# A change to a kernel

A Trainium2 kernel in Tile for eight cores. Each change is traced through the code before it is run; then its result is given, and at the end why.

## The inputs

From the reference program:

~~~python
D_MODEL = 1024
BATCH = 1
SEQ = 2048
DEPTH = 1
DEC_BATCH = 1
DEC_SEQ = 256
PAST_LEN = 128
MIX_WIDTH = D_MODEL
FNET_WIDTH = D_MODEL // 2
FNET_GROUPS = 4
FNET_GROUP_DIM = FNET_WIDTH // FNET_GROUPS
RET_WIDTH = MIX_WIDTH - FNET_WIDTH
RET_HEADS = 4
RET_HEAD_DIM = RET_WIDTH // RET_HEADS
D_FF = 4 * D_MODEL
CHUNK = 128
ROPE_BASE = 10000.0
EPS = 1e-6
N_MOD = 6
IN_WIDTH = FNET_WIDTH + 4 * RET_WIDTH
SPLITS = (FNET_WIDTH, FNET_WIDTH + RET_WIDTH, FNET_WIDTH + 2 * RET_WIDTH, FNET_WIDTH + 3 * RET_WIDTH)
DECAY_OFFSET_FWD = 0.0
DECAY_OFFSET_BWD = 0.5
kernel_name = "hymba_fnet_retnet_adaln_encoder"
_drawn_inputs = setup_float32
def setup_float32(seed: int = 0) -> dict:
    key = jax.random.key(0)
    ks = jax.random.split(key, 16)
    f32 = jnp.float32
    nrm = lambda k, shape, s: jax.random.normal(k, shape, f32) * s
    return {
        "x_prompt": nrm(ks[0], (BATCH, SEQ, D_MODEL), 1.0),
        "x_sample": nrm(ks[1], (DEC_BATCH, DEC_SEQ, D_MODEL), 1.0),
        "c_prompt": nrm(ks[2], (BATCH, D_MODEL), 1.0),
        "c_sample": nrm(ks[3], (DEC_BATCH, D_MODEL), 1.0),
        "ada_w": nrm(ks[4], (DEPTH, D_MODEL, N_MOD * D_MODEL), 0.5 * D_MODEL ** -0.5),
        "ada_b": nrm(ks[5], (DEPTH, N_MOD * D_MODEL), 0.02),
        "norm_mix": 1.0 + nrm(ks[6], (DEPTH, D_MODEL), 0.02),
        "w_in": nrm(ks[7], (DEPTH, D_MODEL, IN_WIDTH), D_MODEL ** -0.5),
        "w_fnet": nrm(ks[8], (DEPTH, FNET_GROUPS, FNET_GROUP_DIM, FNET_GROUP_DIM), FNET_GROUP_DIM ** -0.5),
        "w_out": nrm(ks[9], (DEPTH, MIX_WIDTH, D_MODEL), MIX_WIDTH ** -0.5),
        "norm_mlp": 1.0 + nrm(ks[10], (DEPTH, D_MODEL), 0.02),
        "w_mlp_in": nrm(ks[11], (DEPTH, D_MODEL, D_FF), D_MODEL ** -0.5),
        "w_mlp_out": nrm(ks[12], (DEPTH, D_FF, D_MODEL), D_FF ** -0.5),
        "norm_final": 1.0 + nrm(ks[13], (D_MODEL,), 0.02),
    }
def setup_float32(seed=0):
    import zlib
    import numpy as np
    out = dict(_drawn_inputs(seed))
    spreads = {}
    factors = {'norm_mix': 8.0, 'norm_mlp': 6.355, 'norm_final': 2.75}
    for name, (base, spread) in spreads.items():
        noise = np.random.default_rng([zlib.crc32(name.encode()), seed]).standard_normal(out[name].shape)
        drawn = base * np.exp(spread * noise) if base else spread * noise
        out[name] = __import__('jax').numpy.asarray(drawn.astype(out[name].dtype))
    for name, factor in factors.items():
        out[name] = (out[name] * factor).astype(out[name].dtype)
    return out
def setup_inputs():
    return {k: jnp.asarray(v).astype(jnp.bfloat16) for k, v in setup_float32(0).items()}
~~~

## The kernel

This version passes the check below. Parts that the changes do not touch are left out, as marked.

~~~python
import math
import numpy as np
import ml_dtypes
import concourse.bass as bass
import concourse.tile as tile
from concourse import mybir
from concourse.libnrt import PhysicalAddress, get_dma_mask_from_physical, logical_to_physical_core_id
BF = mybir.dt.bfloat16
F32 = mybir.dt.float32
ACT = mybir.ActivationFunctionType
ALU = mybir.AluOpType
AX = mybir.AxisListType
SP_, SS_ = 2048, 256
D = 1024
EPS = 1e-6
GROUPS = [list(range(8))]
_AX8 = ("core_a", "core_b", "hbm")
def input_shard_spec():
    return {
        "x_sample": (None, _AX8, None),
    }
def _bf(a):
    return np.ascontiguousarray(np.asarray(a, np.float32)).astype(ml_dtypes.bfloat16)
def _tables():
    T = {}
# ... lines 26 to 47 left out
    def rot(pos):
        ang = pos[..., None] * inv
        c, s = np.cos(ang), np.sin(ang)
        return np.stack([np.concatenate([c, c], -1), np.concatenate([-s, s], -1)], -2)
# ... lines 52 to 82 left out
def kernel(tc, ins, outs):
    nc = tc.nc
    T = {k: nc.inline_tensor(v, name="tab_" + k) for k, v in _tables().items()}
    V, S, G, PE = nc.vector, nc.scalar, nc.gpsimd, nc.tensor
    MULT, ADD, SUB = ALU.mult, ALU.add, ALU.subtract
    DEP = mybir.DependencyInfo(mybir.DependencyClass.Sync, mybir.DependencyReason.DATA)
    SCHED = mybir.DependencyInfo(mybir.DependencyClass.NoSync, mybir.DependencyReason.SCHED_ONLY)
    triggers = []
    def exchange(pairs, stream, after=None, **pat):
        outs_ = [o for o, _ in pairs]
        with tc.collective(replica_groups=GROUPS, shared_outs=outs_, sems=1, stream=stream) as cc:
            (recv,) = cc.sems
            inc = 0
            for o, i in pairs:
                inc += cc.remote_dma_broadcast_einops(o, i, remote_sem=recv, **pat)
                if after is not None:
                    tc.add_manual_dep(cc.last_trigger.ins, after.ins.name, DEP)
                if triggers:
                    tc.add_manual_dep(cc.last_trigger.ins, triggers[-1].ins.name, SCHED)
                triggers.append(cc.last_trigger)
            cc.wait_inc(recv, inc, acquire=outs_)
    def route(arm, rank):
        mine = arm.logical % 8
        node = arm.node_id_4
        me = logical_to_physical_core_id(arm.logical, node)
        peer = logical_to_physical_core_id(arm.logical - mine + rank, node)
        pa = PhysicalAddress.from_phys(peer, node_id=node)
        return pa.pnc, pa.rid, get_dma_mask_from_physical(me, peer)
# ... lines 111 to 129 left out
    def load(out, in_, after=None, lag=2):
        d = nc.sync.dma_start(out=out, in_=in_)
        if after is not None:
            tc.add_manual_dep(d.ins, after.ins.name, DEP)
        if len(bulk) >= lag:
            tc.add_manual_dep(d.ins, bulk[-lag].ins.name, DEP)
        bulk.append(d)
        return d
    ORD = {mybir.EngineType.PE, mybir.EngineType.DVE, mybir.EngineType.Activation, mybir.EngineType.SP}
    with (tc.sbuf_pool(name="A", bufs=1) as A, tc.psum_pool(name="ps", bufs=1) as PSP,
          tc.manual_schedule(engines=ORD)):
        def mm(shape=(128, 512), dt=F32):
            return PSP.tile(list(shape), dt, name="mm", tag="mm", bufs=5)
        def trp(shape):
            return PSP.tile(list(shape), BF, name="tr", tag="tr", bufs=2)
        def small(shape):
            return PSP.tile(list(shape), F32, name="sm", tag="sm", bufs=1)
        def sb(name, shape, dt=BF, tag=None, bufs=1):
            return A.tile(list(shape), dt, name=name, tag=tag or name, bufs=bufs)
        def ring(name, shape=(128, 8, 512)):
            return A.tile(list(shape), BF, name=name, tag="w", bufs=11)
        def sl(name):
            return T[name][bass.ds(pid, 1)].squeeze(0)
        adaw = ins["ada_w"][0].rearrange("(k p) n -> p k n", p=128)
        winv = ins["w_in"][0].rearrange("(k p) n -> p k n", p=128)
        adaA = sb("adaA", (128, 8, 256))
        craw = sb("craw", (16, 128))
        xp = sb("xp", (128, 2, 1024), tag="xp")
        xsm = sb("xsm", (32, 1024), tag="xsm")
        identb = sb("identb", (128, 128))
        S.preload_act_table_set("silu_and_others")
        win = [None] * 5
        win[0] = ring("win0")
        S.dma_start(out=win[0][:, 0:8:4, :], in_=winv[:, 0:8:4, 0:512])
        S.dma_start(out=craw[0:8, :], in_=ins["c_prompt"][0].rearrange("(k p) -> k p", p=128))
        S.dma_start(out=craw[8:16, :], in_=ins["c_sample"][0].rearrange("(k p) -> k p", p=128))
        graw = sb("graw", (56, 128))
        graw2 = sb("graw2", (16, 128))
        pid = nc.sync.partition_id()
        G.memset(identb[:], 0.0)
        G.affine_select(out=identb[:], in_=identb[:], compare_op=ALU.not_equal, fill=1.0, base=0,
                        pattern=[[-1, 128]], channel_multiplier=1)
        nc.sync.dma_start(out=adaA[:], in_=adaw[:, :, bass.ds(pid * 256, 256)])
        nc.sync.dma_start(out=xp[:, 0, :], in_=ins["x_prompt"][0][bass.ds(pid * 128, 128), :])
        nc.sync.dma_start(out=xp[:, 1, :], in_=ins["x_prompt"][0][bass.ds(pid * -128 + 1920, 128), :])
        nc.sync.dma_start(out=graw[8:56, :], in_=ins["ada_b"][0].rearrange("(k p) -> k p", p=128))
        nc.sync.dma_start(out=graw[0:8, :], in_=ins["norm_mix"][0].rearrange("(k p) -> k p", p=128))
        nc.sync.dma_start(out=xsm[:], in_=ins["x_sample"][0])
        load(win[0][:, 1:8:4, :], winv[:, 1:8:4, 0:512])
        eps = sb("eps", (128, 1), F32)
        V.memset(eps[:], EPS)
        onesb = sb("onesb", (128, 512))
        V.memset(onesb[:], 1.0)
        cT = sb("cT", (128, 8, 32))
        V.memset(cT[:], 0.0)
        ssq = sb("ssq", (128, 5), F32)
        V.memset(ssq[:], 1.0)
        def warm(n, tag="mm", bufs=5):
            pw = PSP.tile([128, 512], F32, name="pw", tag=tag, bufs=bufs)
            for _ in range(n):
                PE.matmul(pw[:], lhsT=onesb[:, 0:128], rhs=onesb[:], start=True, stop=True)
        warm(8)
        csil = sb("csil", (16, 128))
        junk = sb("junk", (128, 1024), tag="rsq", bufs=2)
        S.activation(csil[:], craw[:], ACT.Silu)
        S.preload_act_table_set("natural_log_exp_and_others")
        pc = trp([128, 16])
        PE.transpose(pc[:], csil[:], identb[0:16, 0:16])
        V.tensor_copy(cT[:, :, 0:2], pc[:].rearrange("p (c k) -> p k c", c=2))
        def mods_mm(wt, Q, nm):
            pm = small([128, 128])
            for k in range(8):
                for q in range(Q):
                    PE.matmul(pm[q * 32:(q + 1) * 32, :], lhsT=cT[:, k, :], rhs=wt[:, k, q * 128:(q + 1) * 128],
                              start=(k == 0), stop=(k == 7), skip_group_check=True)
            mo = sb("mo" + nm, (128, 128))
            last = (S.copy if nm == "B" else V.tensor_copy)(mo[0:32 * Q], pm[0:32 * Q])
            mg = sb("mg" + nm, (Q, 2, 8, 128), tag="st" if nm == "A" else "adaA")
            exchange([(mg[:, c], mo[c:32 * Q:32, :]) for c in range(2)], "m" + nm, repeat="R q f -> S q R f")
            return mg, last
        def mods_t(mg, Q, bT, nm):
            pt = trp([128, 8, 2, Q])
            for r in range(8):
                for c in range(2):
                    PE.transpose(pt[:, r, c, :], mg[:, c, r, :], identb[0:Q, 0:Q])
            mt = sb("mt" + nm, (128, 8 * Q, 2), F32)
            for c in range(2):
                V.tensor_tensor(mt[:, :, c].rearrange("p (r q) -> p r q", r=8), pt[:, :, c, :],
                                bT.rearrange("p (r q) -> p r q", r=8), ADD)
            return mt
        xT = sb("xT", (128, 8, 288))
        hT = sb("hT", (128, 8, 288))
        dg = sb("dg", (128, 2, 128), tag="rt1", bufs=2)
        xns = sb("xns", (32, 1024), tag="xns")
        rawT = []
        def raw_t(t):
            pt = PSP.tile([128, 8, 128], BF, name="rawt", tag="sm", bufs=1) if t else mm((128, 8, 128), BF)
            for k in range(8):
                PE.transpose(pt[:, k, :], xp[:, t, k * 128:(k + 1) * 128], identb[:])
            rawT.append(pt)
        junk2 = sb("junk2", (128, 1024), tag="rsq", bufs=2)
        bia = sb("bia", (128, 2), F32)
        lnv = sb("lnv", (128, 3), F32)
        rstd = sb("rstd", (128, 3), F32)
        def rst(t, P=128):
            S.activation(lnv[0:P, t:t + 1], ssq[0:P, t:t + 1], ACT.Ln, bias=eps[0:P, :], scale=1.0 / D)
            S.activation(rstd[0:P, t:t + 1], lnv[0:P, t:t + 1], ACT.Exp, scale=-0.5)
        mgA, moA = mods_mm(adaA, 2, "A")
        gT = sb("gT", (128, 72), F32)
        for a in (2, 3):
            load(win[0][:, a:8:4, :], winv[:, a:8:4, 0:512], after=moA, lag=9)
        raw_t(0)
        xt_ = [mm((128, 2, 2, 128)) for _ in range(4)]
        warm(2, "tr", 2)
        pg = trp((128, 56))
        PE.transpose(pg[:], graw[:], identb[0:56, 0:56])
        for t in range(2):
            V.scalar_tensor_tensor(junk2[:, 0:512], xp[:, t, 0:512], 1.0, xp[:, t, 0:512], MULT, MULT,
                                   accum_out=ssq[:, t:t + 1])
            S.activation(junk[:, 512:1024], xp[:, t, 512:1024], ACT.Square, accum_out=ssq[:, 3 + t:4 + t])
            S.activation(bia[:, t:t + 1], ssq[:, 3 + t:4 + t], ACT.Identity, bias=eps[:], scale=1.0 / D)
        for t in range(2):
            S.activation(lnv[:, t:t + 1], ssq[:, t:t + 1], ACT.Ln, bias=bia[:, t:t + 1], scale=1.0 / D)
        S.activation(rstd[:, 0:2], lnv[:, 0:2], ACT.Exp, scale=-0.5)
        V.tensor_copy(gT[:, 0:56], pg[:])
        raw_t(1)
        S.copy(xT[:, :, 0:128], rawT[0][:])
        mtA = mods_t(mgA, 2, gT[:, 8:24], "A")
        for t in range(2):
            V.tensor_scalar(dg[:, t, :], identb[:], rstd[:, t:t + 1], None, MULT)
        warm(1, "tr", 2)
        G1 = sb("G1", (128, 8, 2), F32)
        V.scalar_tensor_tensor(G1[:], mtA[:, 8:16, :], 1.0, gT[:, 0:8].unsqueeze(2).to_broadcast([128, 8, 2]), ADD, MULT)
        for b in (0, 2, 1, 3):
            for t in range(2):
                for k in range(2):
                    f0 = (2 * b + k) * 128
                    PE.matmul(xt_[b][:, k, t, :], lhsT=xp[:, t, f0:f0 + 128], rhs=dg[:, t, :], start=True, stop=True)
        def mod1(eng, dst, src, k, c):
            if eng is S:
                S.activation(dst, src, ACT.Identity, bias=mtA[:, k, c:c + 1], scale=G1[:, k, c:c + 1])
            else:
                V.tensor_scalar(dst, src, G1[:, k, c:c + 1], mtA[:, k, c:c + 1], MULT, ADD)
        for k in (0, 4, 1, 5, 2, 6, 3, 7):
            mod1(S if k >= 4 else V, hT[:, k, 0:256], xt_[k // 2][:, k % 2].rearrange("p t i -> p (t i)"), k, 0)
        S.activation(junk[0:32, :], xsm[:], ACT.Square, accum_out=ssq[0:32, 2:3])
        rst(2, 32)
        V.tensor_scalar(xns[:], xsm[:], rstd[0:32, 2:3], None, MULT)
        win1a = []
        def loadw(i, lag=2):
            win[i] = ring(f"win{i}")
            for a in range(2):
                d = load(win[i][:, a * 4:a * 4 + 4, :], winv[:, a * 4:a * 4 + 4, i * 512:(i + 1) * 512],
                         lag=lag if a == 0 else 2)
                if i == 1:
                    win1a.append(d)
        def cst(name, shape, dt=BF, src=None):
            t = sb("c_" + name, shape, dt)
            nc.sync.dma_start(out=t[:], in_=src if src is not None else T[name][:])
            return t
        loadw(2, 4)
        rot = cst("rot", (128, 2, 2, 128), src=sl("rot"))
        rots = cst("rots", (32, 2, 128), src=sl("rots"))
        zeta = cst("zeta", (128, 2, 2, 4), src=sl("zeta"))
        nc.sync.dma_start(out=graw2[0:8, :], in_=ins["norm_mlp"][0].rearrange("(k p) -> k p", p=128))
        nc.sync.dma_start(out=graw2[8:16, :], in_=ins["norm_final"][:].rearrange("(k p) -> k p", p=128))
        zetaf = sb("zetaf", (128, 8), F32)
        V.tensor_copy(zetaf[:].rearrange("p (t h) -> p t h", t=2), zeta[:, :, 1, :])
        loadw(3)
        gam = cst("gam", (128, 1), F32, src=sl("gam"))
        loadw(1)
        cs = cst("cs", (128, 2, 128))
        wf = cst("wf", (128, 4, 128), src=ins["w_fnet"][0].rearrange("g c d -> c g d"))
        loadw(4)
        dft_ = ring("dft", (128, 4096))
        load(dft_[:, 0:1584], sl("dft"))
        dfte = dft_[:, 0:528].rearrange("p (a c f) -> p a c f", a=2, c=4)
        dfto = dft_[:, 528:1584].rearrange("p (c a f) -> p c a f", c=8, a=2)
        mxt = ring("mxt", (128, 4096))
        load(mxt[:, 0:512], T["mask"][:].rearrange("p h i -> p (h i)"))
        load(mxt[:, 512:2560], sl("xi"), lag=3)
        mask = mxt[:, 0:512].rearrange("p (h i) -> p h i", h=4)
        xi = mxt[:, 512:2560].rearrange("p (a h i) -> p a h i", a=2, h=4)
        dfts = cst("dfts", (128, 2, 64), src=sl("dfts"))
        masks = cst("masks", (128, 256), src=sl("masks"))
        adaB = ring("adaB", (128, 8, 512))
        for a in range(2):
            load(adaB[:, a * 4:a * 4 + 4, :], adaw[:, a * 4:a * 4 + 4, bass.ds(pid * 512 + 2048, 512)])
        woutv = ins["w_out"][0].rearrange("(k p) n -> p k n", p=128)
        wout, wout_loads = [], []
        for i in range(2):
            wout.append(ring(f"wout{i}"))
            for a in range(2):
                wout_loads.append((wout[i][:, a * 4:a * 4 + 4, :], woutv[:, a * 4:a * 4 + 4, i * 512:(i + 1) * 512]))
        u = sb("u", (128, 2, 2, 256))
        kr = sb("kr", (128, 2, 512))
        qr = sb("qr", (128, 2, 512), tag="xns")
        v = sb("v", (128, 2, 512), tag="xsm")
        sp = sb("sp", (32, 4, 512))
        def proj(i, t):
            ps = mm()
            for j, k in enumerate((0, 4, 1, 5, 2, 6, 3, 7)):
                PE.matmul(ps[:], lhsT=hT[:, k, t * 128:(t + 1) * 128], rhs=win[i][:, k, :],
                          start=(j == 0), stop=(j == 7))
            return ps
        def rotary(dst, src, cosb, sina, sinb, P, nm, E=V, ops=None):
            t1 = sb("rt1" + nm, (P, 4, 128), tag="rt1", bufs=2)
            t2 = sb("rt2" + nm, (P, 4, 2, 64), tag="rt2", bufs=2)
            s4 = src.rearrange("p (h z d) -> p h z d", h=4, z=2)
            todo = [
                (t1[:], src.rearrange("p (h d) -> p h d", h=4), cosb.unsqueeze(1).to_broadcast([P, 4, 128]), MULT),
                (t2[:, :, 0, :], s4[:, :, 1, :], sina.unsqueeze(1).to_broadcast([P, 4, 64]), MULT),
                (t2[:, :, 1, :], s4[:, :, 0, :], sinb.unsqueeze(1).to_broadcast([P, 4, 64]), MULT),
                (dst, t1[:].rearrange("p h d -> p (h d)"), t2[:].rearrange("p h z d -> p (h z d)"), ADD)]
            for args in todo:
                if ops is None:
                    E.tensor_tensor(*args)
                else:
                    ops.append(lambda args=args: E.tensor_tensor(*args))
        ug = sb("ug", (128, 2, 8, 2, 256), tag="big")
        S.copy(u[:, :, 0, :], proj(0, 0)[:].rearrange("p (z f) -> p z f", z=2))
        S.copy(u[:, :, 1, :], proj(0, 1)[:].rearrange("p (z f) -> p z f", z=2))
        pt2 = trp([128, 8, 32])
        for k in range(8):
            PE.transpose(pt2[:, k, :], xns[:, k * 128:(k + 1) * 128], identb[0:32, 0:32])
        exchange([(ug[:, 0], u[:, 0])], "u0", repeat="R p t f -> S p R t f")
        exchange([(ug[:, 1], u[:, 1])], "u1", after=win1a[0], repeat="R p t f -> S p R t f")
        ue = sb("ue", (128, 2, 8, 256))
        ulo = [ug[:, z, :, 0, :] for z in range(2)]
        uhi = [ug[:, z, 7::-1, 1, :] for z in range(2)]
        def ue_op(z):
            V.tensor_tensor(ue[:, z], ulo[z], uhi[z], ADD)
        uee = [ug[:, z, 0:4, 1, :] for z in range(2)]
        ueo = [ue[:, z, 0:4, :] for z in range(2)]
        def uo_op(z):
            V.tensor_tensor(ulo[z], ulo[z], uhi[z], SUB)
            for c in (0, 2):
                G.tensor_tensor(uee[z][:, c:c + 2], ue[:, z, c:c + 2], ue[:, z, 4 + c:6 + c], ADD)
            for c in (0, 2):
                G.tensor_tensor(ueo[z][:, c:c + 2], ue[:, z, c:c + 2], ue[:, z, 4 + c:6 + c], SUB)
        for k in range(8):
            mod1(V, hT[:, k, 256:288], pt2[:, k, :], k, 1)
        for t in range(2):
            raw = sb(f"rawk{t}", (128, 512), tag="raw", bufs=2)
            S.copy(raw[:], proj(2, t)[:])
            rotary(kr[:, t, :], raw[:], rot[:, t, 0, :], rot[:, t, 1, 0:64], rot[:, t, 1, 64:128], 128, f"k{t}")
            if t == 1:
                S.copy(xT[:, :, 128:256], rawT[1][:])
        pt = trp([128, 8, 32])
        for k in range(8):
            PE.transpose(pt[:, k, :], xsm[:, k * 128:(k + 1) * 128], identb[0:32, 0:32])
# ... lines 381 to 398 left out
        def rotary_ops(t):
            ops = []
            rotary(qr[:, t, :], rawq[t][:], rot[:, t, 0, :], rot[:, t, 1, 0:64], rot[:, t, 1, 64:128], 128, f"q{t}",
                   ops=ops)
            return ops
        def rotary_q(t):
            for op in rotary_ops(t):
                op()
        def qk_t(src):
            pt = trp([128, 4, 2, 128])
            for t in range(2):
                for h in range(4):
                    PE.transpose(pt[:, h, t, :], src[:, t, h * 128:(h + 1) * 128], identb[:])
            return pt
# ... lines 413 to 420 left out
        st = sb("st", (128, 8, 2, 2, 64))
# ... lines 422 to 461 left out
        def sample_t():
            pt = trp([128, 4, 2, 128])
            for jc in range(2):
                for h in range(4):
                    PE.transpose(pt[:, h, jc, :], sgv[:, jc, 1, h * 128:(h + 1) * 128], identb[:])
            S.copy(kTs[:], pt[:])
            pt = trp([128, 4, 32])
            for h in range(4):
                PE.transpose(pt[:, h, :], sp[:, 3, h * 128:(h + 1) * 128], identb[0:32, 0:32])
            S.copy(qTs[:], pt[:])
        cdw = sb("cdw", (128, 3, 4, 128))
        pcd = []
        for i in range(2):
            pcd.append(mm())
            PE.matmul(pcd[i][:], lhsT=cs[:, i, :], rhs=wf[:].rearrange("c g d -> c (g d)"), start=True, stop=True)
        S.preload_act_table_set("silu_and_others")
        pid_a = nc.partition_id(engines=[mybir.EngineType.SP, mybir.EngineType.Activation])
        sgl = sb("sgl", (128, 4, 288))
        for m in range(4):
            ps = mm()
            for k in range(8):
                PE.matmul(ps[:, 0:288], lhsT=win[4][:, k, m * 128:(m + 1) * 128], rhs=hT[:, k, :],
                          start=(k == 0), stop=(k == 7))
            S.activation(sgl[:, m, :], ps[:, 0:288], ACT.Silu)
            if m < 2:
                S.copy(cdw[:, m].rearrange("p g d -> p (g d)"), pcd[m][:])
            if m == 2:
                pqt = qk_t(qr)
                S.copy(qT[:].rearrange("p h (t i) -> p h t i", t=2), pqt[:])
            if m == 2:
                S.activation(cdw[:, 2].rearrange("p g d -> p (g d)"), pcd[1][:], ACT.Copy, scale=-1.0)
        S.preload_act_table_set("natural_log_exp_and_others")
        for i, (o, src) in enumerate(wout_loads):
            load(o, src, after=scan_op if i == 0 else None)
        wmiv = ins["w_mlp_in"][0].rearrange("(k p) n -> p k n", p=128)
        wmov = ins["w_mlp_out"][0].rearrange("(k p) n -> p k n", p=128)
        wmi, wmo = [], []
        for i in range(8):
            wmi.append(ring(f"wmi{i}"))
            load(wmi[i][:], wmiv[:, :, i * 512:(i + 1) * 512])
        for i in range(8):
            wmo.append(ring(f"wmo{i}", (128, 4, 1024)))
            load(wmo[i][:], wmov[:, i * 4:(i + 1) * 4, :])
        mixT = sb("mixT", (128, 8, 288))
        qx = sb("qx", (128, 2, 4, 256), tag="xp")
        for dr in range(2):
            (G if dr else V).tensor_tensor(qx[:, dr], qT[:], xi[:, dr], MULT)
        def rnorm_a(ps, P, nm):
            sq = sb("rsq" + nm, (P, 512), F32, tag="rsq", bufs=2)
            S.activation(sq[:], ps[0:P, :], ACT.Square)
            s1 = sb("rs1" + nm, (P, 4), F32, tag="rs1", bufs=3)
            V.tensor_reduce(s1[:], sq[:].rearrange("p (h e) -> p h e", h=4), AX.X, ADD)
            return ps, P, nm, s1
        def rnorm_b(st_):
            ps, P, nm, s1 = st_
            s2 = sb("rs2" + nm, (P, 4), F32, tag="rs2", bufs=3)
            S.activation(s2[:], s1[:], ACT.Ln, bias=eps[0:P, :], scale=1.0 / 128)
            s3 = sb("rs3" + nm, (P, 4), F32, tag="rs3", bufs=3)
            S.activation(s3[:], s2[:], ACT.Exp, scale=-0.5)
            rn = sb("rn" + nm, (P, 4, 128), tag="rn", bufs=3)
            V.tensor_tensor(rn[:], ps[0:P, :].rearrange("p (h e) -> p h e", h=4),
                            s3[:].unsqueeze(2).to_broadcast([P, 4, 128]), MULT)
            return rn
        PQ = sb("PQ", (128, 2304))
        PQ0, PQ1 = (PQ[:, t * 1024:t * 1024 + 1024].rearrange("p (g z k) -> p g z k", g=4, z=2) for t in range(2))
        PQs = PQ[:, 2048:2304].rearrange("p (g z k) -> p g z k", g=4, z=2)
        def fnet_half(ps, g, par):
            z, f0 = g // 2, g % 2 * 128
            blocks = ps[:, 0:264].rearrange("p (a f) -> p a f", a=4)
            if par:
                for c in range(8):
                    PE.matmul(blocks[:, 1::2, :], lhsT=ulo[z][:, c, f0:f0 + 128], rhs=dfto[:, c],
                              start=(c == 0), stop=(c == 7))
            else:
                for a, src in enumerate((uee, ueo)):
                    for c in range(4):
                        PE.matmul(blocks[:, 2 * a, :], lhsT=src[z][:, c, f0:f0 + 128], rhs=dfte[:, a, c],
                                  start=(c == 0), stop=(c == 3))
        def fnet_evac(ps, g):
            f = ps[:, 0:264].rearrange("p (a z m) -> p z m a", a=4, z=2)
            S.copy(PQ0[:, g].rearrange("p z (m a) -> p z m a", a=4), f[:, :, 0:32, :])
            base = ps[:, 0:264]
            dst = PQ1[:, g].rearrange("p z (n a) -> p z n a", a=4)
            src = bass.AP(base.tensor, base.offset + 229, [list(base.ap[0]), [33, 2], [-1, 32], [-66, 3]])
            V.tensor_copy(dst[:, :, :, 1:4], src)
            src = bass.AP(base.tensor, base.offset + 32, [list(base.ap[0]), [33, 2], [-1, 32]])
            V.tensor_copy(dst[:, :, :, 0], src)
        def fnet_dft(g):
            ps = mm()
            fnet_half(ps, g, 0)
            fnet_half(ps, g, 1)
            fnet_evac(ps, g)
        def fnet_sample():
            ps = mm((128, 4, 2, 32))
            for g in range(4):
                for jc in range(2):
                    PE.matmul(ps[:, g].rearrange("p z k -> p (z k)"), lhsT=sgv[:, jc, 0, g * 128:(g + 1) * 128],
                              rhs=dfts[:, jc, :], start=(jc == 0), stop=(jc == 1))
            S.copy(PQs, ps[:])
        def fnet_w(g):
            ps = mm()
            for lo, hi, src, w in ((0, 128, PQ0, 1), (128, 256, PQ1, 2), (256, 288, PQs, 1)):
                for z in range(2):
                    PE.matmul(ps[:, lo:hi], lhsT=cdw[:, w if z else 0, g, :], rhs=src[:, g, z, :],
                              start=(z == 0), stop=(z == 1))
            S.copy(mixT[:, g, :], ps[:, 0:288])
        sT = sb("sT", (128, 2, 4, 128), tag="u")
        for t in range(2):
            ps = mm((128, 4, 128))
            for h in range(4):
                PE.matmul(ps[:, h, :], lhsT=kT[:, h, t, :], rhs=qT[:, h, t * 128:(t + 1) * 128], start=True, stop=True)
            V.tensor_tensor(sT[:, t], ps[:], mask, MULT)
        def uo_half(g):
            fnet_half(psf[g], g, 1)
            fnet_evac(psf[g], g)
        psf = []
        for g in range(3):
            psf.append(mm())
            fnet_half(psf[g], g, 0)
        sample_t()
        for g in range(3):
            uo_half(g)
        pss = PSP.tile([128, 2, 4, 32], F32, name="pss", tag="tr", bufs=2)
        for jc in range(2):
            for h in range(4):
                PE.matmul(pss[:, jc, h, :], lhsT=kTs[:, h, jc, :], rhs=qTs[:, h, :], start=True, stop=True)
        sTs = sb("sTs", (128, 2, 4, 32))
        V.tensor_tensor(sTs[:], pss[:], masks[:].rearrange("p (a h i) -> p a h i", a=2, h=4), MULT)
        mgB, _ = mods_mm(adaB, 4, "B")
        rns = []
        for t in range(2):
            ps = mm()
            for h in range(4):
                PE.matmul(ps[:, h * 128:(h + 1) * 128], lhsT=sT[:, t, h, :],
                          rhs=v[:, t, h * 128:(h + 1) * 128], start=(h == 0), stop=False, skip_group_check=True)
            for h in range(4):
                for dr in range(2):
                    PE.matmul(ps[:, h * 128:(h + 1) * 128], lhsT=qx[:, dr, h, t * 128:(t + 1) * 128],
                              rhs=pst[:, 2 * h:2 * h + 2, t ^ dr, dr, :], start=False, stop=(dr == 1),
                              skip_group_check=True)
            rns.append(rnorm_a(ps, 128, f"p{t}"))
        rn0 = rnorm_b(rns[0])
        def rn_t(rn, P, lo):
            pt = trp([128, 4, P])
            for h in range(4):
                PE.transpose(pt[:, h, :], rn[:, h, :], identb[0:P, 0:P])
            V.tensor_tensor(mixT[:, 4:8, lo:lo + P], pt[:], sgl[:, :, lo:lo + P], MULT)
        ps = mm()
        for h in range(4):
            for jc in range(2):
                PE.matmul(ps[0:32, h * 128:(h + 1) * 128], lhsT=sTs[:, jc, h, :],
                          rhs=sgv[:, jc, 2, h * 128:(h + 1) * 128], start=(jc == 0), stop=(jc == 1))
        fnet_sample()
        rn1 = rnorm_b(rns[1])
        fnet_dft(3)
        fnet_w(0)
        rn_t(rn0, 128, 0)
        rss = rnorm_a(ps, 32, "s")
        fnet_w(1)
        rn_t(rn1, 128, 128)
        for g in range(2, 4):
            fnet_w(g)
        mtB = mods_t(mgB, 4, gT[:, 24:56], "B")
        gt1, sh2, gt2 = mtB[:, 0:8], mtB[:, 8:16], mtB[:, 24:32]
        G2 = sb("G2", (128, 8, 2), F32)
        V.scalar_tensor_tensor(G2[:], mtB[:, 16:24, :], 1.0, gT[:, 56:64].unsqueeze(2).to_broadcast([128, 8, 2]), ADD, MULT)
        rn2 = rnorm_b(rss)
        gdiag = sb("gdiag", (128, 8, 128), tag="u")
        def parts(lo, hi):
            if lo < 256:
                yield lo, min(hi, 256), 0
            if hi > 256:
                yield max(lo, 256), hi, 1
        def resid(dst, ps, base, gate, m, lo, hi):
            for a, b, c in parts(lo, hi):
                V.scalar_tensor_tensor(dst[:, m, a:b], ps[:, a - lo:b - lo], gate[:, m, c:c + 1], base[:, m, a:b],
                                       MULT, ADD)
        x1T = sb("x1T", (128, 8, 288), tag="hT")
        x2T = sb("x2T", (128, 8, 288), tag="PQ")
        h2T = sb("h2T", (128, 8, 288), tag="ue")
        aT = sb("aT", (128, 32, 288), tag="big")
# ... lines 643 to 645 left out
        def flush(n=99):
            for _ in range(min(n, len(fill))):
                fill.pop(0)()
        def w_out(lo, hi, first=None):
            n = hi - lo
            box, sqs = [], []
            pre = {}
            def some(m, js):
                if m not in pre:
                    pre[m] = mm()
                for j in js:
                    k = korder[j]
                    PE.matmul(pre[m][:, 0:n], lhsT=wout[m // 4][:, k, (m % 4) * 128:(m % 4 + 1) * 128],
                              rhs=mixT[:, k, lo:hi], start=(j == 0), stop=(j == 7))
            for m in range(8):
                some(m, range(8))
                if first and m == 4:
                    first()
                ps = pre[m]
                flush(({1: 2, 2: 1, 3: 2, 4: 2, 5: 2, 6: 2, 7: 2} if lo else {6: 1}).get(m, 0))
                resid(x1T, ps, xT, gt1, m, lo, hi)
                sq = sb(f"sq{lo}{m}", (128, n), tag="sq", bufs=6)
                sqs.append(sq)
                if lo:
                    G.tensor_tensor(sq[:], x1T[:, m, lo:hi], x1T[:, m, lo:hi], MULT)
                else:
                    S.activation(sq[:], x1T[:, m, lo:hi], ACT.Square)
                    for i in range(m - 2, m - 1 if m < 7 else 8):
                        if i > 0 and i % 4:
                            acc = sqs[i // 4 * 4]
                            V.tensor_tensor(acc[:], acc[:], sqs[i][:], ADD)
                def stat(sq=sq if lo else sqs[m // 4 * 4], m=m):
                    if not box:
                        box.append(small([128, n]))
                    PE.matmul(box[0][:], lhsT=onesb[:, 0:128], rhs=sq[:], start=(m == (0 if lo else 3)), stop=(m == 7))
                if lo or m % 4 == 3:
                    fill.append(stat)
            def norm():
                ln = sb(f"ln{lo}", (128, n), F32, tag="ln", bufs=2)
                S.activation(ln[:], box[0][:], ACT.Ln, bias=eps[:], scale=1.0 / D)
                rs = sb(f"rs{lo}", (128, n), tag="rs", bufs=2)
                S.activation(rs[:], ln[:], ACT.Exp, scale=-0.5)
                tmp = sb(f"tmp{lo}", (128, 8, n), tag="s4a")
                box.append(tmp)
                V.tensor_tensor(tmp[:], x1T[:, :, lo:hi], rs[:].unsqueeze(1).to_broadcast([128, 8, n]), MULT)
            def mod(k):
                for a, b, c in parts(lo, hi):
                    if lo == 0 and k % 4 != 2:
                        S.activation(h2T[:, k, a:b], box[1][:, k, a - lo:b - lo], ACT.Identity,
                                     bias=sh2[:, k, c:c + 1], scale=G2[:, k, c:c + 1])
                    else:
                        (G if c else V).tensor_scalar(h2T[:, k, a:b], box[1][:, k, a - lo:b - lo], G2[:, k, c:c + 1],
                                        sh2[:, k, c:c + 1], MULT, ADD)
            fill.append(norm)
            for k in range(8):
                fill.append(lambda k=k: mod(k))
        def mlp_in(lo, hi, m0, m1):
            n = hi - lo
            for m in range(m0, m1):
                ps = mm()
                for k in range(8):
                    PE.matmul(ps[:, 0:n], lhsT=wmi[m // 4][:, k, (m % 4) * 128:(m % 4 + 1) * 128],
                              rhs=h2T[:, k, lo:hi], start=(k == 0), stop=(k == 7))
                rl = sb(f"rl{lo}{m}", (128, n), tag="rl", bufs=3)
                S.activation(rl[:], ps[:, 0:n], ACT.Relu)
                V.tensor_tensor(aT[:, m, lo:hi], rl[:], rl[:], MULT)
                flush(2)
        def mlp_out(lo, hi, nm):
            n = hi - lo
            sqo = sb(f"sqo{nm}", (128, 8, n), tag=("xns", "xsm", "qT")["abc".index(nm)])
            box = []
            def acc(ps, m, k0, k1):
                for k in range(k0, k1):
                    PE.matmul(ps[:, 0:n], lhsT=wmo[k // 4][:, k % 4, m * 128:(m + 1) * 128], rhs=aT[:, k, lo:hi],
                              start=(k == 0), stop=(k == 31))
                    if m == 7 and k == 20:
                        flush(7)
                    if (m, k) == ((1, 8) if nm == "c" else (0, 24)):
                        flush()
            early = {}
            if nm == "a":
                for m in range(2):
                    early[m] = mm()
                    acc(early[m], m, 0, 28)
            for m in range(8):
                ps = early[m] if m in early else mm()
                acc(ps, m, 28 if m in early else 0, 32)
                resid(x2T, ps, x1T, gt2, m, lo, hi)
                V.tensor_tensor(sqo[:, m, :], x2T[:, m, lo:hi], x2T[:, m, lo:hi], MULT)
                def stat(m=m):
                    if m == 0:
                        box.append(small([n, 1]))
                    PE.matmul(box[0][:], lhsT=sqo[:, m, :], rhs=onesb[:, 0:1], start=(m == 0), stop=(m == 7))
                fill.append(stat)
            def part(i, w):
                py = mm((n, w)) if nm == "c" else PSP.tile([n, w], F32, name="py", tag="tr", bufs=2)
                for k in range(w // 128):
                    c = i * (w // 128) + k
                    PE.matmul(py[:, k * 128:(k + 1) * 128], lhsT=x2T[:, c, lo:hi], rhs=gdiag[:, c, :],
                              start=True, stop=True)
                return py
            def fin():
                ln = sb(f"fl{nm}", (n, 1), F32)
                S.activation(ln[:], box[0][:], ACT.Ln, bias=eps[0:n, :], scale=1.0 / D)
                rs = sb(f"fr{nm}", (n, 1), F32)
                S.activation(rs[:], ln[:], ACT.Exp, scale=-0.5)
                y = sb(f"y{nm}", (n, 2, 512), tag={"a": "st", "b": "pso", "c": "kr"}[nm])
                w = 256 if nm == "c" else 512
                yf = y[:].rearrange("p h f -> p (h f)")
                py = [part(i, w) for i in range(1024 // w)]
# ... lines 756 to 760 left out
        def late_t():
            rn_t(rn2, 32, 256)
# ... lines 763 to 796 left out
        def last_store(e0, e1, e2, h):
            hs = slice(h * 512, h * 512 + 512)
            return [e0.dma_start(out=oc[0:7, 112:128, hs], in_=gc[0:112, 0, hs]),
                    e1.dma_start(out=o1[32:128, hs], in_=gc[32:128, 1, hs]),
                    e2.dma_start(out=o1[128:256, hs], in_=gc[:, 2, hs])]
        with tc.If(pid_a == 0):
# ... lines 803 to 811 left out
            for d in own:
                tc.add_manual_dep(d.ins, gbd.ins.name, SCHED)
~~~

## The check

Each version is built for the chip and then run in the instruction-level simulator with its race detector on. The run must end, and the outputs must be finite and agree with the reference within bounds. A version can fail by a data race, a semaphore race, a deadlock, NaN or inf, wrong values, a read of memory that it has not written, or a refusal by the build. The simulator fills memory that was never written with NaN and refuses most reads of bytes that still belong to an earlier tile. Tile gives a tile its slot at its first write; tiles of one tag take their slots in the order in which the code first writes them, while other ready work may be reordered; a deadlock over slots is found when the kernel is built. The race detector takes semaphore waits and drains, with what follows from them, as order. Queue order serves between TensorE's matmuls and transposes, except in the row-tile case below; on another engine it does not order a compute instruction's write after an earlier compute instruction's read, whatever the distance. It also counts as data races, when nothing orders them, two engines on one PSUM bank and 32-partition quadrant, reads included; two matmuls from different row tiles of one tiling mode into one bank and quadrant; and two Pool instructions in which different Q7 cores both read or both write the same 16 partitions, the cores being counted from each operand's start partition. A wait on an engine's compute instruction covers its earlier compute instructions. Most reads of SBUF or PSUM bytes last written under another tensor's name are refused, padding included.

## Change 1, to the kernel above

~~~diff
--- before.py
+++ after.py
@@ -171,11 +171,10 @@
                         pattern=[[-1, 128]], channel_multiplier=1)
         nc.sync.dma_start(out=adaA[:], in_=adaw[:, :, bass.ds(pid * 256, 256)])
         nc.sync.dma_start(out=xp[:, 0, :], in_=ins["x_prompt"][0][bass.ds(pid * 128, 128), :])
-        nc.sync.dma_start(out=xp[:, 1, :], in_=ins["x_prompt"][0][bass.ds(pid * -128 + 1920, 128), :])
         nc.sync.dma_start(out=graw[8:56, :], in_=ins["ada_b"][0].rearrange("(k p) -> k p", p=128))
         nc.sync.dma_start(out=graw[0:8, :], in_=ins["norm_mix"][0].rearrange("(k p) -> k p", p=128))
-        nc.sync.dma_start(out=xsm[:], in_=ins["x_sample"][0])
-        load(win[0][:, 1:8:4, :], winv[:, 1:8:4, 0:512])
+        load(win[0][:, 1:8:4, :], winv[:, 1:8:4, 0:512], lag=9)
+        nc.sync.dma_start(out=xp[:, 1, :], in_=ins["x_prompt"][0][bass.ds(pid * -128 + 1920, 128), :])
         eps = sb("eps", (128, 1), F32)
         V.memset(eps[:], EPS)
         onesb = sb("onesb", (128, 512))
@@ -204,18 +203,16 @@
                               start=(k == 0), stop=(k == 7), skip_group_check=True)
             mo = sb("mo" + nm, (128, 128))
             last = (S.copy if nm == "B" else V.tensor_copy)(mo[0:32 * Q], pm[0:32 * Q])
-            mg = sb("mg" + nm, (Q, 2, 8, 128), tag="st" if nm == "A" else "adaA")
-            exchange([(mg[:, c], mo[c:32 * Q:32, :]) for c in range(2)], "m" + nm, repeat="R q f -> S q R f")
+            mg = sb("mg" + nm, (8 * Q, 2, 128), tag="st" if nm == "A" else "adaA")
+            exchange([(mg[:, c], mo[c:32 * Q:32, :]) for c in range(2)], "m" + nm, repeat="R q f -> S (R q) f")
             return mg, last
         def mods_t(mg, Q, bT, nm):
-            pt = trp([128, 8, 2, Q])
-            for r in range(8):
-                for c in range(2):
-                    PE.transpose(pt[:, r, c, :], mg[:, c, r, :], identb[0:Q, 0:Q])
+            pt = trp([128, 2, 8 * Q])
+            for c in range(2):
+                PE.transpose(pt[:, c, :], mg[:, c, :], identb[0:8 * Q, 0:8 * Q])
             mt = sb("mt" + nm, (128, 8 * Q, 2), F32)
             for c in range(2):
-                V.tensor_tensor(mt[:, :, c].rearrange("p (r q) -> p r q", r=8), pt[:, :, c, :],
-                                bT.rearrange("p (r q) -> p r q", r=8), ADD)
+                V.tensor_tensor(mt[:, :, c], pt[:, c, :], bT, ADD)
             return mt
         xT = sb("xT", (128, 8, 288))
         hT = sb("hT", (128, 8, 288))
@@ -223,12 +220,12 @@
         xns = sb("xns", (32, 1024), tag="xns")
         rawT = []
         def raw_t(t):
-            pt = PSP.tile([128, 8, 128], BF, name="rawt", tag="sm", bufs=1) if t else mm((128, 8, 128), BF)
+            pt = PSP.tile([128, 8, 128], BF, name="rawt", tag="sm", bufs=1) if not t else mm((128, 8, 128), BF)
             for k in range(8):
                 PE.transpose(pt[:, k, :], xp[:, t, k * 128:(k + 1) * 128], identb[:])
             rawT.append(pt)
         junk2 = sb("junk2", (128, 1024), tag="rsq", bufs=2)
-        bia = sb("bia", (128, 2), F32)
+        bia = sb("bia", (128, 1), F32)
         lnv = sb("lnv", (128, 3), F32)
         rstd = sb("rstd", (128, 3), F32)
         def rst(t, P=128):
@@ -238,40 +235,46 @@
         gT = sb("gT", (128, 72), F32)
         for a in (2, 3):
             load(win[0][:, a:8:4, :], winv[:, a:8:4, 0:512], after=moA, lag=9)
+        nc.sync.dma_start(out=xsm[:], in_=ins["x_sample"][0])
         raw_t(0)
-        xt_ = [mm((128, 2, 2, 128)) for _ in range(4)]
-        warm(2, "tr", 2)
+        xt_ = [[mm((128, 4, 128)) for _ in range(2)] for _ in range(2)]
+        warm(1, "tr", 2)
         pg = trp((128, 56))
         PE.transpose(pg[:], graw[:], identb[0:56, 0:56])
-        for t in range(2):
-            V.scalar_tensor_tensor(junk2[:, 0:512], xp[:, t, 0:512], 1.0, xp[:, t, 0:512], MULT, MULT,
-                                   accum_out=ssq[:, t:t + 1])
-            S.activation(junk[:, 512:1024], xp[:, t, 512:1024], ACT.Square, accum_out=ssq[:, 3 + t:4 + t])
-            S.activation(bia[:, t:t + 1], ssq[:, 3 + t:4 + t], ACT.Identity, bias=eps[:], scale=1.0 / D)
-        for t in range(2):
-            S.activation(lnv[:, t:t + 1], ssq[:, t:t + 1], ACT.Ln, bias=bia[:, t:t + 1], scale=1.0 / D)
-        S.activation(rstd[:, 0:2], lnv[:, 0:2], ACT.Exp, scale=-0.5)
+        warm(1, "tr", 2)
+        V.scalar_tensor_tensor(junk2[:, 0:512], xp[:, 0, 0:512], 1.0, xp[:, 0, 0:512], MULT, MULT, accum_out=ssq[:, 0:1])
+        S.activation(junk[:, 512:1024], xp[:, 0, 512:1024], ACT.Square, accum_out=ssq[:, 3:4])
+        S.activation(bia[:], ssq[:, 3:4], ACT.Identity, bias=eps[:], scale=1.0 / D)
+        S.activation(lnv[:, 0:1], ssq[:, 0:1], ACT.Ln, bias=bia[:], scale=1.0 / D)
+        S.activation(rstd[:, 0:1], lnv[:, 0:1], ACT.Exp, scale=-0.5)
         V.tensor_copy(gT[:, 0:56], pg[:])
-        raw_t(1)
-        S.copy(xT[:, :, 0:128], rawT[0][:])
         mtA = mods_t(mgA, 2, gT[:, 8:24], "A")
-        for t in range(2):
-            V.tensor_scalar(dg[:, t, :], identb[:], rstd[:, t:t + 1], None, MULT)
-        warm(1, "tr", 2)
+        V.tensor_scalar(dg[:, 0, :], identb[:], rstd[:, 0:1], None, MULT)
         G1 = sb("G1", (128, 8, 2), F32)
         V.scalar_tensor_tensor(G1[:], mtA[:, 8:16, :], 1.0, gT[:, 0:8].unsqueeze(2).to_broadcast([128, 8, 2]), ADD, MULT)
-        for b in (0, 2, 1, 3):
-            for t in range(2):
-                for k in range(2):
-                    f0 = (2 * b + k) * 128
-                    PE.matmul(xt_[b][:, k, t, :], lhsT=xp[:, t, f0:f0 + 128], rhs=dg[:, t, :], start=True, stop=True)
+        def normed(t):
+            for k in (0, 4, 1, 5, 2, 6, 3, 7):
+                PE.matmul(xt_[t][k // 4][:, k % 4, :], lhsT=xp[:, t, k * 128:(k + 1) * 128], rhs=dg[:, t, :],
+                          start=True, stop=True)
+        normed(0)
         def mod1(eng, dst, src, k, c):
             if eng is S:
                 S.activation(dst, src, ACT.Identity, bias=mtA[:, k, c:c + 1], scale=G1[:, k, c:c + 1])
             else:
                 V.tensor_scalar(dst, src, G1[:, k, c:c + 1], mtA[:, k, c:c + 1], MULT, ADD)
-        for k in (0, 4, 1, 5, 2, 6, 3, 7):
-            mod1(S if k >= 4 else V, hT[:, k, 0:256], xt_[k // 2][:, k % 2].rearrange("p t i -> p (t i)"), k, 0)
+        S.activation(junk[:], xp[:, 1, :], ACT.Square, accum_out=ssq[:, 1:2])
+        rst(1)
+        S.activation(dg[:, 1, :], identb[:], ACT.Copy, scale=rstd[:, 1:2])
+        ps00 = mm()
+        order0 = (0, 4, 1, 5, 2, 6, 3, 7)
+        for t in range(2):
+            for k in order0:
+                mod1(S if t and k >= 4 else V, hT[:, k, t * 128:(t + 1) * 128], xt_[t][k // 4][:, k % 4, :], k, 0)
+            for k in order0[t * 4:t * 4 + 4]:
+                PE.matmul(ps00[:], lhsT=hT[:, k, 0:128], rhs=win[0][:, k, :], start=(k == 0), stop=(k == 7))
+            if t == 0:
+                normed(1)
+        raw_t(1)
         S.activation(junk[0:32, :], xsm[:], ACT.Square, accum_out=ssq[0:32, 2:3])
         rst(2, 32)
         V.tensor_scalar(xns[:], xsm[:], rstd[0:32, 2:3], None, MULT)
@@ -280,14 +283,14 @@
             win[i] = ring(f"win{i}")
             for a in range(2):
                 d = load(win[i][:, a * 4:a * 4 + 4, :], winv[:, a * 4:a * 4 + 4, i * 512:(i + 1) * 512],
-                         lag=lag if a == 0 else 2)
+                         lag=lag)
                 if i == 1:
                     win1a.append(d)
         def cst(name, shape, dt=BF, src=None):
             t = sb("c_" + name, shape, dt)
             nc.sync.dma_start(out=t[:], in_=src if src is not None else T[name][:])
             return t
-        loadw(2, 4)
+        loadw(2, 3)
         rot = cst("rot", (128, 2, 2, 128), src=sl("rot"))
         rots = cst("rots", (32, 2, 128), src=sl("rots"))
         zeta = cst("zeta", (128, 2, 2, 4), src=sl("zeta"))
@@ -313,8 +316,8 @@
         dfts = cst("dfts", (128, 2, 64), src=sl("dfts"))
         masks = cst("masks", (128, 256), src=sl("masks"))
         adaB = ring("adaB", (128, 8, 512))
-        for a in range(2):
-            load(adaB[:, a * 4:a * 4 + 4, :], adaw[:, a * 4:a * 4 + 4, bass.ds(pid * 512 + 2048, 512)])
+        adaB_loads = [(adaB[:, a * 4:a * 4 + 4, :], adaw[:, a * 4:a * 4 + 4, bass.ds(pid * 512 + 2048, 512)])
+                      for a in range(2)]
         woutv = ins["w_out"][0].rearrange("(k p) n -> p k n", p=128)
         wout, wout_loads = [], []
         for i in range(2):
@@ -328,7 +331,7 @@
         sp = sb("sp", (32, 4, 512))
         def proj(i, t):
             ps = mm()
-            for j, k in enumerate((0, 4, 1, 5, 2, 6, 3, 7)):
+            for j, k in enumerate(order0 if i == 0 else range(8)):
                 PE.matmul(ps[:], lhsT=hT[:, k, t * 128:(t + 1) * 128], rhs=win[i][:, k, :],
                           start=(j == 0), stop=(j == 7))
             return ps
@@ -347,12 +350,13 @@
                 else:
                     ops.append(lambda args=args: E.tensor_tensor(*args))
         ug = sb("ug", (128, 2, 8, 2, 256), tag="big")
-        S.copy(u[:, :, 0, :], proj(0, 0)[:].rearrange("p (z f) -> p z f", z=2))
+        S.copy(u[:, :, 0, :], ps00[:].rearrange("p (z f) -> p z f", z=2))
+        S.copy(xT[:, :, 0:128], rawT[0][:])
         S.copy(u[:, :, 1, :], proj(0, 1)[:].rearrange("p (z f) -> p z f", z=2))
         pt2 = trp([128, 8, 32])
         for k in range(8):
             PE.transpose(pt2[:, k, :], xns[:, k * 128:(k + 1) * 128], identb[0:32, 0:32])
-        exchange([(ug[:, 0], u[:, 0])], "u0", repeat="R p t f -> S p R t f")
+        exchange([(ug[:, 0], u[:, 0])], "u0", after=win1a[0], repeat="R p t f -> S p R t f")
         exchange([(ug[:, 1], u[:, 1])], "u1", after=win1a[0], repeat="R p t f -> S p R t f")
         ue = sb("ue", (128, 2, 8, 256))
         ulo = [ug[:, z, :, 0, :] for z in range(2)]
@@ -491,7 +495,7 @@
             if m == 2:
                 S.activation(cdw[:, 2].rearrange("p g d -> p (g d)"), pcd[1][:], ACT.Copy, scale=-1.0)
         S.preload_act_table_set("natural_log_exp_and_others")
-        for i, (o, src) in enumerate(wout_loads):
+        for i, (o, src) in enumerate(adaB_loads + wout_loads):
             load(o, src, after=scan_op if i == 0 else None)
         wmiv = ins["w_mlp_in"][0].rearrange("(k p) n -> p k n", p=128)
         wmov = ins["w_mlp_out"][0].rearrange("(k p) n -> p k n", p=128)
@@ -587,7 +591,6 @@
                 PE.matmul(pss[:, jc, h, :], lhsT=kTs[:, h, jc, :], rhs=qTs[:, h, :], start=True, stop=True)
         sTs = sb("sTs", (128, 2, 4, 32))
         V.tensor_tensor(sTs[:], pss[:], masks[:].rearrange("p (a h i) -> p a h i", a=2, h=4), MULT)
-        mgB, _ = mods_mm(adaB, 4, "B")
         rns = []
         for t in range(2):
             ps = mm()
@@ -614,6 +617,7 @@
         fnet_sample()
         rn1 = rnorm_b(rns[1])
         fnet_dft(3)
+        mgB, _ = mods_mm(adaB, 4, "B")
         fnet_w(0)
         rn_t(rn0, 128, 0)
         rss = rnorm_a(ps, 32, "s")
@@ -621,10 +625,13 @@
         rn_t(rn1, 128, 128)
         for g in range(2, 4):
             fnet_w(g)
-        mtB = mods_t(mgB, 4, gT[:, 24:56], "B")
-        gt1, sh2, gt2 = mtB[:, 0:8], mtB[:, 8:16], mtB[:, 24:32]
-        G2 = sb("G2", (128, 8, 2), F32)
-        V.scalar_tensor_tensor(G2[:], mtB[:, 16:24, :], 1.0, gT[:, 56:64].unsqueeze(2).to_broadcast([128, 8, 2]), ADD, MULT)
+        late = {}
+        def mods_b():
+            mtB = mods_t(mgB, 4, gT[:, 24:56], "B")
+            late.update(gt1=mtB[:, 0:8], sh2=mtB[:, 8:16], gt2=mtB[:, 24:32])
+            late["G2"] = sb("G2", (128, 8, 2), F32)
+            V.scalar_tensor_tensor(late["G2"][:], mtB[:, 16:24, :], 1.0,
+                                   gT[:, 56:64].unsqueeze(2).to_broadcast([128, 8, 2]), ADD, MULT)
         rn2 = rnorm_b(rss)
         gdiag = sb("gdiag", (128, 8, 128), tag="u")
         def parts(lo, hi):
@@ -657,8 +664,14 @@
                     k = korder[j]
                     PE.matmul(pre[m][:, 0:n], lhsT=wout[m // 4][:, k, (m % 4) * 128:(m % 4 + 1) * 128],
                               rhs=mixT[:, k, lo:hi], start=(j == 0), stop=(j == 7))
+            if lo == 0:
+                for m in range(2):
+                    some(m, range(8))
+                mods_b()
+            gt1, sh2, G2 = late["gt1"], late["sh2"], late["G2"]
             for m in range(8):
-                some(m, range(8))
+                if m > 1 or lo:
+                    some(m, range(8))
                 if first and m == 4:
                     first()
                 ps = pre[m]
@@ -730,7 +743,7 @@
             for m in range(8):
                 ps = early[m] if m in early else mm()
                 acc(ps, m, 28 if m in early else 0, 32)
-                resid(x2T, ps, x1T, gt2, m, lo, hi)
+                resid(x2T, ps, x1T, late["gt2"], m, lo, hi)
                 V.tensor_tensor(sqo[:, m, :], x2T[:, m, lo:hi], x2T[:, m, lo:hi], MULT)
                 def stat(m=m):
                     if m == 0:
~~~

### Trace

1. Hunks in order.
 - SP loads: `xp[:,1]` and `xsm` move later; the `win[0][:, 1:8:4]` load gets `lag=9`.
 - `mg` becomes (8Q, 2, 128) with pattern `"R q f -> S (R q) f"`; `mods_t` does 2 transposes instead of 16.
 - `raw_t(0)` moves to tag "sm", `raw_t(1)` to "mm".
 - Norm: `xt_` becomes four one-bank tiles, `bia` one column, the t=1 statistics go wholly to ScalarE, and `ps00` is accumulated inside the loop.
 - `loadw` uses its lag for both halves; `loadw(2, 3)`.
 - `adaB` loads move behind `scan_op`; `mods_mm(adaB, 4, "B")` moves after `fnet_dft(3)`.
 - `u0` gains `after=win1a[0]`; `proj` order changes; the `xT` copy moves.
 - `mods_b` runs inside `w_out`, with results in the dict `late`.

2. SP order. The lag test is `len(bulk) >= lag`. The first win0 load sees 0 entries, the pair a=2,3 sees 1 and 2, so lag 9 adds no edge. `loadw(2, 3)` sees 3 entries, and `bulk[-3]` is the first win0 load: an earlier load, no cycle. `xsm` now sits behind loads that wait for `moA`. Does `moA` need `xsm`? It needs `adaA`, `cT` and `pm`; `adaA` is loaded first on SP and `craw` comes on the ACT queue. The first readers of `xsm` (Square, then `tensor_scalar`, later the transposes) come later and depend on the DMA.

3. The modulation exchange. For Q=2 the old consumer read `mg[q, c, r, :]` into column r·2+q. The new destination row is R·2+q: rank 0 rows 0–1, rank 3 rows 6–7, rank 7 rows 14–15, each pair c writing 128 columns. All 16×2×128 elements are written. Source rows `mo[c:64:32]` are c and c+32, two of them, as before. Q=4 fills rows 0–31. Per-partition bytes fall from 4096 to 512, inside "st" and "adaA". Whether the einops helper accepts the group `(R q)` on the partition axis is not shown; each sender's rows form one contiguous partition block, so the leading dimension alone steps partitions, as the Trainium skill's SBUF page demands.

4. `mods_t`. Input `mg[:, c, :]` is [16,128], identity 16×16, output [128,16] bf16 at columns c·16: runs are even and word-aligned, so the paired-slot rule for 2-byte transposes is satisfied. `tensor_tensor` reads one PSUM operand and `bT` = `gT[:, 8:24]`, 16 columns; output `mt[:, :, c]` has 16. For B, `gT[:, 24:56]` is 32 columns against 32. Column r·Q+q agrees with the old layout.

5. PSUM slots, tag "mm" (5). Earlier `pw` is never read and frees after its matmuls. First writes: `xt_[0][0]`, `xt_[0][1]`, `ps00`, `xt_[1][0]`, `xt_[1][1]`, which makes five. The sixth is `raw_t(1)`: it needs an `xt_[0]` slot, released by the t=0 `mod1` calls on VectorE, which wait only for `normed(0)`. `proj(0, 1)` then takes the other, `proj(2, 0)` and `proj(2, 1)` take `xt_[1]`/`ps00` slots. `rawT[1]` keeps one until the `xT[:, :, 128:256]` copy after `proj(2, 1)`; no tile needed for that copy waits on it.

6. Tags "sm" and "tr". `rawT[0]` (8·128·2 = 2048 bytes, one bank) follows `pm`, released by the `mo` copy. It is read by `S.copy(xT[:, :, 0:128], rawT[0][:])`, long before `mods_mm` B takes "sm". On "tr": `pc`, `pw`, `pg`, `pw`, `pt`. The last takes the slot of `pg` or `pw`; `pg`'s reader `V.tensor_copy(gT...)` precedes `mods_t`'s VectorE work and needs no later PE instruction. No ring of waits.

7. `ps00`. t=0 issues k = 0,4,1,5 with `start=(k == 0)` on the very first; t=1 issues 2,6,3,7 with `stop=(k == 7)` on the very last. Both trips read `hT[:, k, 0:128]`, all written by t=0's eight `mod1`. Does `normed(1)`, between the halves, clear its bits? Those `start=True` matmuls target `xt_[1]` banks; a first-matmul flag clears only its own 2 KiB bank. The group survives. Within each `xt_` bank the repeated starts harm nothing, since every region is a single matmul.

8. Queue cycle around it. PE: `normed(0)`, four `ps00` matmuls, `normed(1)`, four more. VectorE: t=0 mods, then t=1 k=0..3. ScalarE: Square, Ln, Exp, Copy into `dg[:, 1, :]`, then t=1 k≥4. `normed(1)` needs `xp` and `dg[:,1]`, whose inputs are `xp`, `eps` and `identb`. It closes. At t=1 VectorE reads `xt_[1][0]` and ScalarE `xt_[1][1]`: different banks.

9. Statistics. For t=1, `ssq[:, 1:2]` is the full 1024-column sum and `rst(1)` uses `eps` as bias; for t=0 the halves combine through `bia` = ssq3/D + eps. Both give mean square plus eps. `rstd[:, 1:2]` as ACTIVATE scale is a [128,1] pointer operand, which the ScalarE page allows. The functions keep the active set, Copy being filler in every set.

10. `u0` gating. `win1a[0]` is appended by `loadw(1)`, textually before the exchange; that load's lag dependency is on the first win3 load. `u1` already depended on it and the triggers are chained; neither it nor the SP loads ahead of it wait for anything behind the `u0` exchange, so no new cycle shows.

11. Weight ring, 11 slots. First writes remain win0, win2, win3, win1, win4, dft, mxt, adaB, wout0, wout1, wmi0. wmi1..wmi7 reuse seven freed slots, wmo0 takes adaB's, wmo1 wout0's. wmo0 now waits for the later `mods_mm` B on PE, which needs adaB, loaded ahead of everything in that SP run. Could `scan_op` depend on adaB? Its line is left out, but it gated `wout_loads` on the same SP queue before, and `mods_mm` B comes after the scan in the code. PE work between it and `mods_mm` B (fnet, retention) uses no wmo.

12. `late`. `w_out` with lo=0 computes m=0,1, calls `mods_b()`, then reads `late`; inner `mod` closes over the local `sh2`, `G2`. A call with lo>0 first would raise KeyError; the calls are left out, though `fill` use is written for lo=0 leading. `mlp_out` reads `late["gt2"]`, after `w_out`. Two "mm" tiles wait while "tr" serves the transposes, and `rn2` has already been emitted to free its `ps`. m=0,1 are skipped in the later loop by `if m > 1 or lo`, so no double accumulation. mgB's wait needs only the exchange, whose source copy precedes on ScalarE.

13. Weighing: no fault follows from the printed lines. The riskiest new access is the split `ps00` accumulation beside `normed(1)`, closed by the separate banks and the one start on k=0; the unseen handling of `(R q)` is the remaining doubt. Forecast: the version should pass.

Verdict before the run: it passes the check (chance of passing: 83 in 100).

### Result

The version passed the check.

## Why change 1 passed

A near version read memory that it had not written, or went out of bounds:

~~~text
concourse.bass_interp.WorkerFailure: Worker process crashed during simulation: 1 (exit code 1), 2 (exit code 1), 3 (exit code 1), 4 (exit code 1), 5 (exit code 1), 6 (exit code 1), 7 (exit code 1), 8 (exit code 1)
Worker 1 raised RuntimeError: Attempt to read data for psum tensor mm_200 (id: 8) accessed memory that's potentially conflicting with
- pw_134 (line 187, id: 1)
(The other workers' errors are in this exception's `raised`, and on stderr.)
~~~

From that version to this one:

~~~diff
--- before.py
+++ after.py
@@ -266,7 +266,14 @@
         rst(1)
         S.activation(dg[:, 1, :], identb[:], ACT.Copy, scale=rstd[:, 1:2])
+        ps00 = mm()
+        order0 = (0, 4, 1, 5, 2, 6, 3, 7)
         for t in range(2):
-            for k in (0, 4, 1, 5, 2, 6, 3, 7):
+            for k in order0:
                 mod1(S if t and k >= 4 else V, hT[:, k, t * 128:(t + 1) * 128], xt_[t][k // 4][:, k % 4, :], k, 0)
+            for k in order0[t * 4:t * 4 + 4]:
+                PE.matmul(ps00[:], lhsT=hT[:, k, 0:128], rhs=win[0][:, k, :], start=(k == 0), stop=(k == 7))
+            if t == 0:
+                normed(1)
+        raw_t(1)
         S.activation(junk[0:32, :], xsm[:], ACT.Square, accum_out=ssq[0:32, 2:3])
         rst(2, 32)
@@ -325,7 +332,5 @@
         def proj(i, t):
             ps = mm()
-            for j, k in enumerate((0, 4, 1, 5, 2, 6, 3, 7) if i == 0 else range(8)):
-                if (i, t, j) == (0, 0, 4):
-                    normed(1)
+            for j, k in enumerate(order0 if i == 0 else range(8)):
                 PE.matmul(ps[:], lhsT=hT[:, k, t * 128:(t + 1) * 128], rhs=win[i][:, k, :],
                           start=(j == 0), stop=(j == 7))
@@ -346,6 +351,5 @@
                     ops.append(lambda args=args: E.tensor_tensor(*args))
         ug = sb("ug", (128, 2, 8, 2, 256), tag="big")
-        S.copy(u[:, :, 0, :], proj(0, 0)[:].rearrange("p (z f) -> p z f", z=2))
-        raw_t(1)
+        S.copy(u[:, :, 0, :], ps00[:].rearrange("p (z f) -> p z f", z=2))
         S.copy(xT[:, :, 0:128], rawT[0][:])
         S.copy(u[:, :, 1, :], proj(0, 1)[:].rearrange("p (z f) -> p z f", z=2))
~~~

The place most easily broken is the read `xt_[t][k // 4][:, k % 4, :]` by `mod1` in the t=1 trip. Its only writer is `normed(1)`. In this version that call stands at the end of the t=0 trip, under `if t == 0:`, so both `xt_[1]` tiles are written before the t=1 `mod1` calls in code order, and Tile makes those reads wait for the matmuls.

In the near version the loop ran `mod1` for both trips first. `normed(1)` sat in `proj`, under `if (i, t, j) == (0, 0, 4):`, and `proj(0, 0)` was called only after the loop. The t=1 reads therefore had no earlier writer. The message reports a read of PSUM tensor `mm_200` whose bytes conflict with `pw_134`, the unread tile of `warm`, which shares tag "mm". The message does not name the operand, but the two `xt_[1]` tiles are the only "mm" tiles that the differing lines leave read before any write, so `mm_200` is one of them.

The deciding rule is the check's own: most reads of bytes last written under another tensor's name are refused, as here. The code shows why no write came first.

The split `ps00` group is sound too. `normed(1)` falls between its halves but targets other banks, and by the PSUM page a first-matmul flag clears only its own 2 KiB bank. What the chip would do with the near version was not run.

The trace in hindsight. The forecast was right. Steps 5 and 8 came nearest to the deciding fact: step 5 lists `xt_[1][0]` and `xt_[1][1]` as first written right after `ps00`, and step 8 puts `normed(1)` between the two `ps00` halves. Neither asks whether that write precedes the t=1 `mod1` reads, which is the point the near version failed on; step 13 names the `ps00` split as the riskiest access instead. Step 5 is too narrow where it says that the t=0 `mod1` calls wait only for `normed(0)`: they also read `mtA` and `G1`, and so wait for the modulation exchange. Both are computed earlier in the code, so its conclusion stands. Steps 11 and 12 rested on left-out lines, `scan_op` and the `w_out` calls, and step 3 left open how the helper takes `(R q)`. The pass settles these in the simulator: the pattern builds, no cycle arises, and `late` is filled before it is read.

To carry over. When a producer call is moved into a helper or a loop trip, find the first read of each tile it writes and check that the write stands earlier in code order, since Tile takes its dependencies from that order.
